# A change to a kernel

A Trainium2 kernel in Tile. Each change is traced through the code before it is run; then its result is given, and at the end why.

## The inputs

From the reference program:

~~~python
D_MODEL = 1024
BATCH = 1
SEQ = 1024
DEPTH = 2
N_MIXERS = 2
EXPAND = 2
D_INNER = EXPAND * D_MODEL
A_CHUNK = 128
A_GROUPS = 8
A_GROUP_DIM = D_INNER // A_GROUPS
B_HEADDIM = 64
B_HEADS = D_INNER // B_HEADDIM
B_GROUPS = 8
B_HEADS_PER_GROUP = B_HEADS // B_GROUPS
B_STATE = 128
B_CONV = 4
B_CHUNK = 128
B_GN = B_GROUPS * B_STATE
B_CONV_DIM = D_INNER + 2 * B_GN
B_IN_DIM = D_INNER + B_CONV_DIM + B_HEADS
N_A_LAYERS = (DEPTH + 1) // N_MIXERS
N_B_LAYERS = DEPTH // N_MIXERS
NORM_EPS = 1e-6
LN_EPS = 1e-5
kernel_name = "hybrid_sgu_ssd_interleaved"
_drawn_inputs = setup_inputs
def setup_inputs(seed: int = 0) -> dict:
    key = jax.random.key(seed)
    ks = jax.random.split(key, 20)
    f32 = jnp.float32
    nA, nB = N_A_LAYERS, N_B_LAYERS
    x = jax.random.normal(ks[0], (BATCH, SEQ, D_MODEL), f32)
    norm_w = 1.0 + 0.02 * jax.random.normal(ks[1], (DEPTH, D_MODEL), f32)
    final_norm_w = 1.0 + 0.02 * jax.random.normal(ks[2], (D_MODEL,), f32)
    a_w_in = jax.random.normal(ks[3], (nA, D_MODEL, 3 * D_INNER), f32) * D_MODEL ** -0.5
    a_ln_w = 1.0 + 0.02 * jax.random.normal(ks[4], (nA, D_INNER), f32)
    a_ln_b = 0.02 * jax.random.normal(ks[5], (nA, D_INNER), f32)
    a_w_s = jax.random.normal(ks[6], (nA, A_GROUPS, A_CHUNK, A_CHUNK), f32) * A_CHUNK ** -0.5
    a_b_s = 1.0 + 0.1 * jax.random.normal(ks[7], (nA, A_GROUPS, A_CHUNK), f32)
    a_w_out = jax.random.normal(ks[8], (nA, D_INNER, D_MODEL), f32) * D_INNER ** -0.5
    b_w_in = jax.random.normal(ks[9], (nB, D_MODEL, B_IN_DIM), f32) * D_MODEL ** -0.5
    b_conv_w = jax.random.normal(ks[10], (nB, B_CONV, B_CONV_DIM), f32) * B_CONV ** -0.5
    b_conv_b = 0.02 * jax.random.normal(ks[11], (nB, B_CONV_DIM), f32)
    dt0 = jnp.exp(jax.random.uniform(ks[12], (nB, B_HEADS), f32, np.log(1e-3), np.log(1e-1)))
    b_dt_bias = dt0 + jnp.log(-jnp.expm1(-dt0))
    b_a_log = jnp.log(jax.random.uniform(ks[13], (nB, B_HEADS), f32, 1.0, 16.0))
    b_d_skip = 1.0 + 0.1 * jax.random.normal(ks[14], (nB, B_HEADS), f32)
    b_norm_w = 1.0 + 0.02 * jax.random.normal(ks[15], (nB, D_INNER), f32)
    b_w_out = jax.random.normal(ks[16], (nB, D_INNER, D_MODEL), f32) * D_INNER ** -0.5
    return {"x": x, "norm_w": norm_w, "final_norm_w": final_norm_w,
            "a_w_in": a_w_in, "a_ln_w": a_ln_w, "a_ln_b": a_ln_b, "a_w_s": a_w_s, "a_b_s": a_b_s,
            "a_w_out": a_w_out,
            "b_w_in": b_w_in, "b_conv_w": b_conv_w, "b_conv_b": b_conv_b, "b_dt_bias": b_dt_bias,
            "b_a_log": b_a_log, "b_d_skip": b_d_skip, "b_norm_w": b_norm_w, "b_w_out": b_w_out}
def setup_inputs(seed=0):
    import zlib
    import numpy as np
    out = dict(_drawn_inputs(seed))
    spreads = {}
    factors = {'final_norm_w': 2.783,
     'a_ln_w': 7.191,
     'a_ln_b': 6.761,
     'b_conv_b': 3.19,
     'b_norm_w': 4.342}
    for name, (base, spread) in spreads.items():
        noise = np.random.default_rng([zlib.crc32(name.encode()), seed]).standard_normal(out[name].shape)
        drawn = base * np.exp(spread * noise) if base else spread * noise
        out[name] = __import__('jax').numpy.asarray(drawn.astype(out[name].dtype))
    for name, factor in factors.items():
        out[name] = (out[name] * factor).astype(out[name].dtype)
    return out
~~~

## The kernel

This version passes the check below. Parts that the changes do not touch are left out, as marked.

~~~python
from contextlib import ExitStack, nullcontext
import concourse.bass as bass
import concourse.tile as tile
from concourse import mybir
from concourse.masks import make_identity
from concourse._compat import with_exitstack
F32 = mybir.dt.float32
F32R = mybir.dt.float32r
AF = mybir.ActivationFunctionType
ALU = mybir.AluOpType
PSUM = bass.MemoryType.PSUM
DRAM = bass.MemoryType.DRAM
P = 128
T = 1024
# ... lines 15 to 19 left out
G = 8
# ... lines 21 to 45 left out
):
# ... lines 47 to 51 left out
    cst = ctx.enter_context(tc.tile_pool(name="cst", bufs=1))
    sb = ctx.enter_context(tc.tile_pool(name="sb", bufs=1))
    psum = ExitStack()
    ctx.enter_context(psum)
    ps = [psum.enter_context(tc.tile_pool(name="ps", bufs=1, space=PSUM))]
    dr = ctx.enter_context(tc.tile_pool(name="dr", bufs=1, space=DRAM))
    def s8(shape, name, dt=F32):
        return sb.tile(shape, dt, name=name, tag="s8", bufs=16)
    def q4(shape, name):
        return sb.tile(shape, F32, name=name, tag="q4", bufs=6)
    def k2(shape, name, dt=F32):
        return sb.tile(shape, dt, name=name, tag="k2", bufs=4)
    def k1(shape, name):
        return sb.tile(shape, F32, name=name, tag="k1", bufs=3)
    def tiny(shape, name):
        return sb.tile(shape, F32, name=name, tag="tiny", bufs=8)
    def wr(shape, name="wr"):
        return sb.tile(shape, F32, name=name, tag="wr", bufs=4)
    def wh(shape):
        return sb.tile(shape, F32R, name="wh", tag="wh", bufs=3)
    def wl(shape):
        return sb.tile(shape, F32R, name="wl", tag="wl", bufs=3)
    def acc(name):
        return ps[0].tile([P, 512], F32, name=name, tag="acc", bufs=6)
    def acc2(name):
        return ps[0].tile([P, 2, 512], F32, name=name, tag="acc2", bufs=2)
    n_sm = [2]
    def sm(name):
        return ps[0].tile([P, 512], F32, name=name, tag="sm", bufs=n_sm[0])
    def new_psum(name):
        psum.close()
        n_sm[0] = 4
        ps[0] = psum.enter_context(tc.tile_pool(name=name, bufs=1, space=PSUM))
    def split(hi, lo, src, eng=None, sign=1.0):
# ... lines 86 to 112 left out
    def rsqrt_b(dst, v, r, n, rows=P):
# ... lines 114 to 120 left out
        nc.vector.tensor_tensor(dst, r, u, ALU.mult)
    def rsqrt(dst, src, scale, eps, n, rows=P):
        v = tiny([P, 8], "rv")[:rows, :n]
        nc.vector.tensor_scalar(v, src, scale, eps, ALU.mult, ALU.add)
        rsqrt_b(dst, v, rsqrt_a(v, n, rows), n, rows)
# ... lines 126 to 139 left out
    class Block:
# ... lines 141 to 147 left out
        def add(self, dst, kh, j):
            o = 0
            for w in self.W(kh, j):
                n = w.shape[1]
                nc.gpsimd.dma_start(out=dst[:, :, o:o + n], in_=w.rearrange("(k p) n -> p k n", p=P),
                                    accum_op=ALU.add)
                o += n
# ... lines 155 to 166 left out
        def fourth(self):
            b21 = self.b[1, 0]
            if self.eng is not None:
# ... lines 170 to 174 left out
        def sums(self):
            if self.t2 is None:
# ... lines 177 to 184 left out
        def prep(self, n, lo=None):
            b = self.b
            if self.eng is not None:
                self.sum_up(n)
            src = {1: b[0, 0], 2: b[1, 0], 4: b[1, 0], 7: b[0, 1], 3: b[1, 1]}.get(n)
            if src is None:
# ... lines 191 to 202 left out
        def mm(self, n, i, post=True, halves=(0, 1)):
            Xh, Xl = self.H[("A11", "A12", "S4", "A22", "S1", "S2", "S3")[n - 1]]
            Y = self.Y[n]
            on = {6: 1, 7: 1, 3: 5}.get(n, n)
# ... lines 207 to 226 left out
        def post(self, n, i, parts=(0, 1)):
# ... lines 228 to 234 left out
            elif n == 4 and a is self.acc[1][i]:
                self.done("C21", i, a, None)
            elif n == 7 and 1 in parts and 4 in self.acc:
                self.done("C21", i, self.acc[4][i], self.u[7][:, i])
            elif n == 5:
                self.done("C22", i, a, self.u[7][:, i])
            elif n == 3:
                self.done("C12", i, a, self.u[6][:, i])
        def run(self, order=(1, 2, 6, 7, 4, 5, 3), behind={}, unit=None, lo=None):
# ... lines 244 to 246 left out
            for n in order:
                if n not in self.Y:
                    self.prep(n, lo)
                for i in range(self.units):
                    if unit is not None:
# ... lines 252 to 255 left out
    v_d = [dr.tile([P, NT, 256], F32, name=f"v_d{g}") for g in range(G)]
    stats = cst.tile([P, NT, G, 6], F32, name="stats")
    def v_block(gp):
        def done(name, i, a, b):
# ... lines 260 to 263 left out
            if b is None:
# ... lines 265 to 267 left out
            t0 = th * 4 + 2 * i
            for q in range(2):
                nc.vector.bn_stats(out=stats[:, t0 + q, g, :], in_=vt[:, q, :])
            (nc.gpsimd if gp else nc.sync).dma_start(out=v_d[g][:, t0:t0 + 2, :], in_=vt)
# ... lines 272 to 275 left out
    prow, prow2 = k1([P, P], "prow"), k1([P, P], "prow2")
    def head():
        blk = v_block(0)
        V, S, G = nc.vector, nc.scalar, nc.gpsimd
        TTv, TTg = V.tensor_tensor, G.tensor_tensor
        rows, F, TP, ss, rs = {}, {}, {}, {}, {}
        def load_x(t, dst):
            nc.sync.dma_start(out=dst, in_=xr[t])
            rows[t] = dst
            F[t] = dst.rearrange("p (h k t) -> p h k t", h=2, k=4)
        def sq(t):
# ... lines 287 to 294 left out
        def rs_b(t):
            r = tiny([P, 8], "rs")
            rsqrt_b(r[:, 0:2], ss[t][:, 0:2], ss[t + 1], 2)
            rs[t], rs[t + 1] = r[:, 0:1], r[:, 1:2]
        def norm(t):
            for kh in (0, 1) if t < 4 else (1, 0):
                xh = rows[t][:, kh * 512:(kh + 1) * 512]
                V.scalar_tensor_tensor(xh, xh, rs[t], nwb[kh], ALU.mult, ALU.mult)
# ... lines 303 to 319 left out
        def yhi(n, src, eng=S.copy):
            blk.Y[n] = (wh([P, 4, 256]), wl([P, 4, 256]))
            eng(out=blk.Y[n][0], in_=src)
        def ylo(n, src, eng=TTv):
# ... lines 324 to 353 left out
        sq(0), sq(1), rs_a(0), rs_b(0), sq(2)
        norm(0), tr(0), norm(1), tr(1)
        hi("A11", 0, TP[0][0]), copy(0, 0), sq(3), hi("A12", 0, TP[0][1])
# ... lines 357 to 363 left out
        blk.mm(1, 0, False), sq(4), blk.post(1, 0), sq(5)
# ... lines 365 to 376 left out
        yhi(4, b[1, 0]), hi("A22", 4, TP[4][1]), copy(4, 1), sq(6), sq(7)
# ... lines 378 to 456 left out
    for gp in range(G // 2):
        if gp == 1:
            second.run((2, 6, 7, 4, 5, 3))
        elif gp:
            v_block(gp).run()
        if gp == 1:
            ws = q4([P, G, P], "ws")
            nc.sync.dma_start(out=ws, in_=a_w_s[0].rearrange("g t s -> t g s"))
            nc.gpsimd.affine_select(out=ws, in_=ws, pattern=[[0, G], [-1, P]], compare_op=ALU.is_ge,
                                    fill=0.0, base=0, channel_multiplier=1)
            bsb = q4([P, G, P], "bsb")
            nc.sync.dma_start(out=bsb, in_=a_b_s[0].rearrange("g t -> (g t)").partition_broadcast(P))
            wcT_d = dr.tile([P, G, P], F32, name="wcT_d")
            addb_d = dr.tile([P, G, 2, P], F32, name="addb_d")
# ... lines 471 to 502 left out
    y_d, tail = [], []
    for g in range(G):
# ... lines 505 to 514 left out
        def done_zu(name, i, a, b):
# ... lines 516 to 518 left out
            if j == 0:
                if b is not None:
# ... lines 521 to 528 left out
            mx = sm("mx")
            for q in range(4):
                nc.tensor.matmul(out=mx[:, q * P:(q + 1) * P], lhsT=v[:, th * 4 + q, m * P:(m + 1) * P],
                                 rhs=mw[:, 0, :], start=True, stop=True)
            tmp = k2([P, 4, P], "mxs")
            nc.vector.scalar_tensor_tensor(
                tmp, mx.rearrange("p (a b) -> p a b", a=4), lnw(c),
                mw[:, 1 + m, :].unsqueeze(1).broadcast_to([P, 4, P]), ALU.mult, ALU.add)
            yv = y[:, m, th * 512:(th + 1) * 512].rearrange("p (a b) -> p a b", a=4)
            nc.vector.scalar_tensor_tensor(yv, tmp, (1.0, -1.0)[th], yv, ALU.mult, ALU.mult)
        y_d.append(dr.tile([P, 2, T], F32, name=f"y_d{g}"))
        store = lambda: nc.gpsimd.dma_start(out=y_d[-1], in_=y)
        blk = Block(HS, lambda kh, j: [a_w_in[kh * 512:(kh + 1) * 512, j * DI + g * 256:j * DI + (g + 1) * 256]],
                    False, done_zu)
        if g < G - 1:
            blk.run(behind={6: normalize})
            for m in range(2):
                for th in range(2):
                    mix(m, th)
            store()
        else:
            blk.run((1, 2, 6, 7, 4, 5), {6: normalize})
    class Out:
        def __init__(self, src, w, scale, res, accs, keep, order):
            self.src, self.w, self.scale, self.res, self.accs, self.keep = src, w, scale, res, accs, keep
            self.order, self.had, self.late, self.raw = order, set(), [], {}
            self.A, self.B, self.ops, self.acc, self.u, self.ss, self.guess = {}, {}, {}, {}, {}, {}, {}
            self.Y3 = []
        def half(self, th, nb):
            return self.u[{(0, 0): "u1", (0, 1): "u2", (1, 0): "c21", (1, 1): "u3"}[th, nb]]
        def row(self, th, tt, nb):
            return self.half(th, nb)[tt]
        def load_a(self, i, kh, c):
            if c % 2 == 0:
                self.A[i, kh, c // 2] = s8([P, 4, 512], "ya")
            raw = self.a(i, kh, c)
            g = 4 * kh + c
            src = self.src[g][:, :, i * 512:(i + 1) * 512]
            if self.scale is None:
                nc.sync.dma_start(out=raw, in_=src)
            else:
                self.raw[i, kh, c] = self.scale(raw, src, g, i)
        def ready(self, i, kh, c):
            if (i, kh, c) in self.raw:
                self.raw.pop((i, kh, c))()
        def wv(self, kh, nb, q):
            r = kh * 1024 + q * 512
            return self.w[r:r + 512, nb * 512:(nb + 1) * 512].rearrange("(k p) n -> p k n", p=P)
        def load_b(self, kh, nb, q):
            t = self.B[kh, nb, q] = s8([P, 4, 512], "wb")
            nc.sync.dma_start(out=t, in_=self.wv(kh, nb, q))
        def b12_plus(self, kh, q):
            t = self.B[0, 1, q]
            nc.scalar.mul(t, t, -1.0)
            nc.gpsimd.dma_start(out=t, in_=self.wv(kh, kh, q), accum_op=ALU.add)
        def a(self, i, kh, c):
            return self.A[i, kh, c // 2][:, 2 * (c % 2):2 * (c % 2) + 2, :]
        def b(self, kh, nb, c):
            return self.B[kh, nb, c // 2][:, 2 * (c % 2):2 * (c % 2) + 2, :]
        def prep(self, n, c):
            if (n, c) in self.ops:
                return
            self.fetch(n, c)
            A, B = self.a, self.b
            (i, j), (k, l) = {1: ((0, 0), (0, 0)), 7: ((0, 0), (0, 1)), 2: ((0, 1), (1, 0)),
                              6: ((0, 0), (0, 0)), 4: ((1, 1), (1, 0)), 5: ((1, 0), (0, 1))}[n]
            x, y = A(i, j, c), B(k, l, c)
            self.ready(i, j, c)
            xh, xl = (sb.tile([P, 2, 512], F32R, name=m, tag="wr", bufs=4) for m in ("xh", "xl"))
            yh, yl = wh([P, 2, 512]), wl([P, 2, 512])
            split(xh, xl, x, sign=-1.0 if n == 6 else 1.0)
            split(yh, yl, y)
            self.ops[n, c] = (xh, xl), (yh, yl)
            if n == 1 and self.scale is None:
                self.add(x, self.src[c][:, :, 512:1024])
                if c % 2:
                    self.b12_plus(1, c // 2)
            elif n == 7:
                self.add(B(0, 0, c), y)
            elif n == 2:
# ... lines 609 to 620 stand in the diff
                    self.b12_plus(0, 1)
                nc.vector.tensor_tensor(out=A(1, 0, c), in0=A(1, 0, c), in1=A(1, 1, c), op=ALU.add)
        def fetch(self, n, c):
            need = {1: (("a", 0, 0), ("b", 0, 0), ("b", 0, 1)), 2: (("a", 0, 1), ("b", 1, 0)), 22: (("a", 1, 1),),
                    4: (("b12", 0, 1), ("a", 1, 0)), 5: (("b", 1, 1),)}.get(n, ())
            for kind, i, k in need:
                self.get(kind, i, k, c)
        def get(self, kind, i, k, c):
            at = kind, i, k, c if kind == "a" else c // 2
            if at not in self.had:
                self.had.add(at)
                (self.load_a if kind == "a" else self.load_b)(*at[1:])
        def product(self, n, hook=None):
            if n in (1, 2, 5):
                self.acc[n] = self.accs(n)
            if n == 4:
                t = s8([P, 4, 512], "u")
                self.u["c21"] = [t[:, k, :] for k in range(4)]
                for i in range(4):
                    nc.sync.dma_start(out=t[:, i, :], in_=self.res(4 + i, 0))
            o = self.acc[n] = self.acc[{7: 1, 6: 1, 4: 1, 3: 5}.get(n, n)]
            more = n not in (1, 2, 5)
            seq = [(m, c) for m in self.order[:6] for c in range(4)]
            now = n != 2 or self.order[1] == 7
            for c in range(4):
                self.prep(n, c)
                at = seq.index((n, c)) + 1
                if at < len(seq):
                    self.prep(*seq[at])
                self.flush()
                if hook is not None:
                    hook(n, c)
                X, Y = self.ops.pop((n, c))
                for i in range(4):
                    for k in range(2):
                        mm3(o[i], [m[:, k, i * P:(i + 1) * P] for m in X], [m[:, k, :] for m in Y],
                            not more and c == 0 and k == 0, c == 3 and k == 1, more)
                    if c == 3 and i and now:
                        self.post(n, i - 1)
                    if c == 3 and i == 3 and now:
                        self.post(n, i)
                    if n == (2 if self.order[1] == 7 else 6) and i == 0:
                        self.add(self.row(0, c, 0), self.res(c, 0))
                    if n == 4 and i == 3:
                        self.add(self.row(1, c, 1), self.res(4 + c, 1))
                    if n == 5 and i == 3:
                        self.add(self.row(0, c, 1), self.res(c, 1))
                    yield
        def prep_last(self, c):
            if c % 2 == 0:
                self.Y3.append((s8([P, 4, 512], "yh", F32R), s8([P, 4, 512], "yl", F32R)))
            s_ = slice(2 * (c % 2), 2 * (c % 2) + 2)
            split(self.Y3[-1][0][:, s_], self.Y3[-1][1][:, s_], self.b(1, 1, c))
        def prep_unit(self, i, eng=None):
            h_, l_ = wh([P, 8, P]), wl([P, 8, P])
            for q in range(2):
                s_ = slice(4 * q, 4 * q + 4)
                split(h_[:, s_], l_[:, s_], self.A[0, 1, q][:, :, i * P:(i + 1) * P], eng)
            self.ops[3, i] = h_, l_
        def last_mm(self, i):
            o = self.acc[3] = self.acc[5]
            Yh, Yl = zip(*self.Y3)
            if (3, i) not in self.ops:
                self.prep_unit(i)
            X = self.ops.pop((3, i))
            for k in range(8):
                mm3(o[i], [m[:, k, :] for m in X], [m[k // 4][:, k % 4, :] for m in (Yh, Yl)],
                    False, k == 7, True)
        def post(self, n, i):
            u, a = self.u, self.acc[n][i]
            if i == 0 and n in (1, 7):
                t = s8([P, 4, 512], "u")
                u["u1" if n == 1 else "u2"] = [t[:, k, :] for k in range(4)]
            if i % 2 == 0 and n == 6:
                t = q4([P, 2, 512], "u")
                u.setdefault("u3", []).extend([t[:, 0, :], t[:, 1, :]])
            if n == 1:
                nc.scalar.copy(out=u["u1"][i], in_=a)
            elif n == 7:
                nc.vector.tensor_tensor(out=u["u2"][i], in0=u["u1"][i], in1=a, op=ALU.subtract)
            elif n == 6:
# ... lines 702 to 712 left out
        def soon(self, n, i, f):
            if i < 3 or n in (5, 3):
                f()
            else:
                self.late.append(f)
        def square(self, th, tt, nb):
# ... lines 719 to 721 left out
            junk = sb.tile([P, 512], mybir.dt.bfloat16, name="junk", tag="k1", bufs=3)
# ... lines 723 to 731 left out
        def rstd_a(self, th, tt):
            ss = self.ss[th, tt]
            nc.vector.scalar_tensor_tensor(ss[:, 2:3], ss[:, 1:2], 1.0 / D, ss[:, 0:1], ALU.mult, ALU.add)
            self.guess[th, tt] = rsqrt_a(ss[:, 2:3], 1)
        def rstd_b(self, th, tt):
            ss = self.ss.pop((th, tt))
            rsqrt_b(ss[:, 3:4], ss[:, 2:3], self.guess.pop((th, tt)), 1)
# ... lines 739 to 747 left out
    def store_h1(th, tt, nb):
        queue = nc.sync if nb else nc.scalar
        queue.dma_start(out=h1_d[th * 4 + tt][:, nb * 512:(nb + 1) * 512], in_=ao.row(th, tt, nb))
    def hook_a(n, c):
        if n == 1:
            ao.fetch(1, min(c + 2, 3))
        elif n == 7:
            ao.fetch(2, c), ao.fetch(22, c)
        elif n in (2, 6, 4):
# ... lines 757 to 765 left out
    def from_a():
# ... lines 767 to 774 left out
        for n in (1, 7, 2, 6, 4):
            for i, _ in enumerate(ao.product(n, hook_a)):
                if n == 1 and i in (0, 2):
                    mix(i // 2, 0)
                    if i == 2:
                        store()
# ... lines 781 to 783 left out
    dtr = k1([P, 256], "dtr")
    z_d = [dr.tile([P, 2, T], F32, name=f"z_d{g}") for g in range(G)]
# ... lines 786 to 789 left out
    def z_block(b):
        wide = 256 if b < 3 else 128
        def done(name, i, a, u):
            th, j = 2 - int(name[1]), int(name[2]) - 1
            zt = k2([P, 512], "zt")
            if u is not None:
# ... lines 796 to 801 left out
            late.append(rest)
# ... lines 803 to 808 left out
    def dt_load():
# ... lines 810 to 814 left out
        w0 = sb.tile([P, 4, 64], F32R, name="wdt", tag="k1", bufs=3)
        split(w0[:, :, 0:32], w0[:, :, 32:64], raw[:, 4:8])
        return [w1[:, 0:4], w0], [w1[:, 0:4], w1[:, 4:8]]
    def dt_mm(th, w):
        pd = sm("pd")
        for kh in range(2):
            X = H2[(("S1", "A22"), ("A11", "A12"))[th][kh]]
            for k in range(4):
                for x_ in X:
                    nc.tensor.matmul(out=pd[0:64, :], lhsT=w[th][kh][:, k, :], rhs=x_[:, k, :],
                                     start=kh + k == 0 and x_ is X[0], stop=kh + k == 4 and x_ is X[1])
# ... lines 826 to 836 left out
    def into_b():
# ... lines 838 to 841 left out
        def norm(th, tt, rs):
            row = nrm[th, tt] = q4([P, D], "nrm")
            for nb in (0, 1) if th else (1, 0):
                cl = slice(nb * 512, (nb + 1) * 512)
                V.scalar_tensor_tensor(row[:, cl], ao.row(th, tt, nb), rs, nwb[:, cl], ALU.mult, ALU.mult)
# ... lines 847 to 893 left out
        def rs(tt):
# ... lines 895 to 917 left out
        norm(0, 0, rs(0))
# ... lines 919 to 925 left out
        norm(0, 1, rs(1))
# ... lines 927 to 933 left out
        norm(0, 2, rs(2))
# ... lines 935 to 938 left out
        norm(0, 3, rs(3))
# ... lines 940 to 999 left out
    V = nc.vector
    cs_d = dr.tile([8, NH, P], F32, name="cs_d")
    ecs_d = dr.tile([NH, T], F32, name="ecs_d")
    def decays():
# ... lines 1004 to 1046 left out
        last = dtw[:, 3, :]
        for j in range(2):
            nc.scalar.copy(out=last[:, j * P:(j + 1) * P],
                           in_=ecs[:, j * P + P - 1:j * P + P].broadcast_to([P, P]))
        for i, src in enumerate((dt, dte, cs, last)):
# ... lines 1052 to 1062 left out
    def convolve():
        finish()
        if todo:
            late.append(todo.pop(0)())
    def conv_ops(dst, src, ch, halo=None):
        n = src.shape[1]
        def tap(s):
            nc.vector.scalar_tensor_tensor(dst[:, s:], src[:, :n - s], convw(3 - s, ch), dst[:, s:],
                                           ALU.mult, ALU.add)
            if halo is not None:
                nc.vector.scalar_tensor_tensor(dst[:, :s], halo[:, 3 - s:3], convw(3 - s, ch), dst[:, :s],
                                               ALU.mult, ALU.add)
        return [lambda: nc.scalar.activation(dst, src, AF.Identity, scale=convw(3, ch), bias=convb(ch)),
                lambda: tap(1), lambda: tap(2), lambda: tap(3)]
    def xbc_block(kind, gs):
        held, halos = {}, {}
# ... lines 1079 to 1084 left out
        def out(th, i, j, src, halo=None):
# ... lines 1086 to 1089 left out
            dst = k2([P, 512], "xc")
            for op in conv_ops(dst, src, (c - DI) // P, halo):
                op()
            def rest():
                nc.scalar.activation(dst, dst, AF.Silu)
                nc.scalar.dma_start(out=xbc_d[g][:, th, m, :], in_=dst)
            return rest
        def done(name, i, a, u):
            th, j = 2 - int(name[1]), int(name[2]) - 1
            if u is not None:
                nc.vector.tensor_tensor(out=u, in0=a, in1=u, op=ALU.add)
                a = u
            if th == 0:
                halo = halos[i, j] = tiny([P, 8], "halo")[:, 0:3]
                nc.vector.tensor_copy(out=halo, in_=a[:, 509:512])
                todo.append(lambda: out(0, i, j, a))
                if (i, j) in held:
                    todo.append(lambda: out(1, i, j, held[i, j], halo))
            elif (i, j) in halos:
                todo.append(lambda: out(1, i, j, a, halos[i, j]))
# ... lines 1110 to 1118 left out
    plain = [g for g in range(G) if g not in SPILT]
    sts = [{} for _ in range(G)]
    queue = []
    def drain(n=1):
        for _ in range(min(n, len(queue))):
            for f in queue.pop(0):
                f()
    def projections():
        seq = [(g, kind) for g in plain for kind in ("x", "bc")] + [(G - 1, "z")]
# ... lines 1128 to 1142 left out
        def push(g, kind, m, a):
            if m == 0:
                sts[g][kind] = s8([P, 2, T], kind)
            if kind == "z":
                queue.append([lambda: nc.scalar.activation(sts[g][kind][:, m, :], a.rearrange("p a b -> p (a b)"),
# ... lines 1148 to 1150 left out
            n = len(queue)
            ops = [[o] for o in ops]
            if queue:
                queue[-1] += ops.pop(0)
            queue.extend(ops)
            if m == 1:
                queue.append([lambda: nc.scalar.activation(sts[g][kind], sts[g][kind], AF.Silu)])
            return len(queue) - n
# ... lines 1159 to 1164 left out
        last = 0
        for i, (g, kind) in enumerate(seq):
            for m in range(2):
                drain(len(queue) - last)
                ab = acc2("ab")
                for kh in range(2):
                    for th in (1, 0):
                        for k in range(4):
                            mm3(ab[:, th, :], [w[:, k, m * P:(m + 1) * P] for w in W[i, kh]],
                                [h_[:, k, :] for h_ in H2[f"A{2 - th}{kh + 1}"]], kh == 0 and k == 0,
                                kh == 1 and k == 3)
                            if (kh, th, k) == (1, 0, 3):
                                last = push(g, kind, m, ab)
# ... lines 1178 to 1181 left out
                    elif (m, kh) == (1, 0):
                        prep(i + 1, 1)
    pj = projections()
    def blocks():
# ... lines 1186 to 1193 left out
        def unit(b, n, i):
# ... lines 1195 to 1197 left out
            if b is bs[-1]:
                if n in (1, 6, 7):
                    late.append(todo.pop(0)())
            elif next(small, 0) == 0 and todo and (turn[0] % 2 or len(todo) > 3):
                late.append(todo.pop(0)())
            b.mm(n, i, b is not bs[-1] or n != 5)
            if b is bs[-1] and n == 7:
# ... lines 1205 to 1207 left out
        for at, (k, n) in enumerate(seq[1:], 1):
            b, nxt = bs[k], bs[k + 1] if k + 1 < len(bs) else None
            if at + 1 < len(seq):
                k2_, n2 = seq[at + 1]
# ... lines 1212 to 1215 left out
            if nxt is not None:
                if n == 1 or at == 1:
# ... lines 1218 to 1220 left out
                elif n == 7:
                    nxt.sums_a()
                elif n == 5:
                    nxt.load(1, 0)
                    nxt.sums_b()
                elif n == 4:
                    nxt.load(1, 1)
            elif n == 6:
                next(pj)
            elif n == 5:
                next(a21)
            elif n == 4:
# ... lines 1233 to 1246 left out
    ss_d = dr.tile([G, T], F32, name="ss_d")
    rs_d = dr.tile([G, T], F32, name="rs_d")
    def prefetch(g, th):
# ... lines 1250 to 1254 left out
        if g < G - 1:
# ... lines 1256 to 1261 left out
    class Scan:
        def __init__(self, g, eng):
            self.g, self.st, self.eng = g, sts[g], eng
            self.wl, self.tp, self.cw, self.ps, self.state = {}, {}, {}, {}, {}
            if g < G - 1:
                gd.append(dr.tile([P, 2, T], F32, name=f"g_d{g}"))
            else:
                gd.append(self.st["x"])
# ... lines 1270 to 1273 left out
        def z(self, c, n=1):
            if self.g == G - 1:
# ... lines 1276 to 1282 left out
            tp = self.tp[c] = sm("tp")
            for i, m in enumerate((0, 1, 2)):
                nc.tensor.transpose(out=tp[:, i * P:(i + 1) * P], in_=self.x(m, c), identity=ident)
            nc.tensor.matmul(out=tp[:, 384:512], lhsT=self.x(2, c), rhs=self.x(3, c), start=True, stop=True)
        def decay(self, c):
            wl = self.wl[c]
            for j in range(4):
                nc.scalar.activation(wl[:, j, :], wl[:, j, :], AF.Relu, scale=-1.0,
                                     bias=tokc(2, c, self.g)[:, j:j + 1])
            nc.scalar.activation(wl, wl, AF.Exp, scale=-1.0)
        def tokens(self, c):
            g, tp = self.g, self.tp.pop(c)
            w = self.cw[c] = q4([P, 1024], "cw")
            xdt, xdw = (w[:, i * 256:(i + 1) * 256].rearrange("p (h d) -> p h d", h=4) for i in range(2))
            V.tensor_tensor(out=xdt, in0=tp[:, 0:256].rearrange("p (h d) -> p h d", h=4),
                            in1=tokc(0, c, g).unsqueeze(2).broadcast_to([P, 4, 64]), op=ALU.mult)
            V.tensor_tensor(out=w[:, 640:768], in0=tp[:, 384:512], in1=mask, op=ALU.mult)
            if c < 7:
                nc.scalar.copy(out=w[:, 512:640], in_=tp[:, 256:384])
                nc.gpsimd.tensor_tensor(out=xdw, in0=xdt,
                                        in1=tokc(1, c, g).unsqueeze(2).broadcast_to([P, 4, 64]), op=ALU.mult)
        def weights(self, c):
            wl = self.wl[c]
            V.tensor_tensor(out=wl, in0=wl, in1=self.cw[c][:, 640:768].unsqueeze(1).broadcast_to([P, 4, P]),
                            op=ALU.mult)
        def pe_b(self, c, ends=None):
            w, wl = self.cw[c], self.wl.pop(c)
            yy = sm("yy")
            for j in range(4):
                pt, f = j // 2, j % 2
                nc.tensor.matmul(out=yy[f * 64:(f + 1) * 64, pt * P:(pt + 1) * P], lhsT=w[:, j * 64:(j + 1) * 64],
                                 rhs=wl[:, j, :], start=True, stop=True)
            if c > 0:
                for pt in range(2):
                    nc.tensor.matmul(out=yy[:, 256 + pt * P:384 + pt * P],
                                     lhsT=self.state[c - 1][:, pt * P:(pt + 1) * P], rhs=self.x(3, c),
                                     start=True, stop=True)
            sp = None
            if c < 7 or ends is not None:
                sp = sm("sp")
            if c < 7:
                nc.tensor.matmul(out=sp[:, 0:256], lhsT=w[:, 512:640], rhs=w[:, 256:512], start=True, stop=True)
            if ends is not None:
                ends.sum_b(sp[:, 256:512])
            self.ps[c] = yy, sp
        def carry(self, c):
            if 0 < c < 7:
                s_ = self.state[c] = k1([P, 256], "state")
                db = tok_of["decb"][:, c * NH + 4 * self.g:c * NH + 4 * self.g + 4]
                self.eng.tensor_tensor(out=s_.rearrange("p (h d) -> p h d", h=4),
                                       in0=self.state[c - 1].rearrange("p (h d) -> p h d", h=4),
                                       in1=db.unsqueeze(2).broadcast_to([P, 4, 64]), op=ALU.mult)
        def update(self, c):
            if c == 0:
                self.state[0] = k1([P, 256], "state")
                V.tensor_copy(out=self.state[0], in_=self.ps[0][1][:, 0:256])
            elif c < 7:
                V.tensor_tensor(out=self.state[c], in0=self.ps[c][1][:, 0:256], in1=self.state[c], op=ALU.add)
        def y(self, c):
            if self.g == G - 1:
                return self.z(c)
            return self.cw[c][:, 768:1024].rearrange("p (m l) -> p m l", m=2)
        def out(self, c):
            yy, t2 = self.ps.pop(c)[0], self.y(c)
            if c > 0:
                t1 = k1([P, 2, P], "t1")
                V.tensor_tensor(out=t1, in0=yy[:, 256:512].rearrange("p (m l) -> p m l", m=2),
                                in1=self.st["ze", c // 4][:, 2:4, c % 4 * P:c % 4 * P + P], op=ALU.mult)
            for pt in range(2):
                V.scalar_tensor_tensor(t2[:, pt, :], self.x(pt, c), dsk[:, 2 * self.g + pt:2 * self.g + pt + 1],
                                       yy[:, pt * P:(pt + 1) * P], ALU.mult, ALU.add)
            if c > 0:
                self.eng.tensor_tensor(out=t2, in0=t2, in1=t1, op=ALU.add)
        def gate(self, c):
            if self.g < G - 1:
                self.eng.tensor_tensor(out=self.z(c), in0=self.z(c), in1=self.y(c), op=ALU.mult)
            self.cw.pop(c)
        def gate_half(self, th):
            y = self.z(4 * th, 4)
            V.tensor_tensor(out=y, in0=y, in1=self.st["z"][:, :, th * 512:(th + 1) * 512], op=ALU.mult)
# ... lines 1363 to 1380 stand in the diff
            nc.sync.dma_start(out=ss_d[self.g, th * 512:(th + 1) * 512].rearrange("(h t) -> h t", h=2),
                              in_=self.sr[0:65:64])
    def group_rstd(g, t0, n):
        c = n // P
        sv = tiny([P, 8], "sv")[:, 0:c]
        nc.sync.dma_start(out=sv, in_=ss_d[g, t0:t0 + n].rearrange("(p c) -> p c", c=c))
        got = []
        def guess():
            nc.vector.tensor_scalar(sv, sv, 1.0 / 256, NORM_EPS, ALU.mult, ALU.add)
            got.append(rsqrt_a(sv, c))
# ... lines 1391 to 1398 stand in the diff
            n = min(2 - g % 2, G - 1 - g) or 1
            t = q4([P, 2, 512], "rb")
            nc.sync.dma_start(out=t[:, 0:n], in_=rs_d[g:g + n, th * 512:(th + 1) * 512].partition_broadcast(P))
            for k in range(n):
                rbs[g + k, th] = t[:, k]
        return rbs[g, th]
    def gscale(raw, src, g, th):
        rb = weights(g, th)
        if g < G - 1:
            nc.sync.dma_start(out=raw, in_=src)
            src = raw
        def scale():
            for m in range(2):
                V.scalar_tensor_tensor(raw[:, m, :], src[:, m, :], bnw(2 * g + m, th), rb, ALU.mult, ALU.mult)
        return scale
    outr = out.rearrange("(c p) d -> c p d", p=P)
    def accs_b(n):
        if n == 1:
            return [t[:, i, :] for t in [acc2("bo") for _ in range(2)] for i in range(2)]
        return [sm("bo") for _ in range(4)]
    bo = Out(gd, b_w_out, gscale, lambda t, nb: h1_d[t][:, nb * 512:(nb + 1) * 512], accs_b, False,
             (1, 2, 7, 6, 4, 5, 3))
    end = {}
    def hook_b(n, c):
        last, get = end["scan"], bo.get
        at = n, c
        if at == (1, 0):
            for k in (2, 3):
                get("a", 0, 0, k)
            get("b", 0, 0, 2)
            for k in (0, 1):
# ... lines 1430 to 1451 stand in the diff
            elif c == 1:
                get("a", 0, 1, 3)
            elif c == 2:
                get("a", 1, 1, 0), get("a", 1, 1, 1)
            if c % 2 == 0:
                bo.b12_plus(1, c // 2)
            bo.ready(1, 0, c)
            bo.add(bo.a(0, 0, c), bo.a(1, 0, c))
        elif n == 7:
            if c == 0:
                get("a", 1, 1, 2), get("a", 1, 1, 3)
            bo.ready(1, 1, c)
            bo.sums(2, c)
        elif n == 6:
            bo.sums(6, c)
            if c % 2 == 0:
                get("b12", 0, 1, c)
            if c == 0:
                end["fnwb"] = q4([P, D], "fnwb")
                nc.sync.dma_start(out=end["fnwb"], in_=final_norm_w.partition_broadcast(P))
            elif c == 3:
                bo.b12_plus(0, 0)
        elif n == 4:
            bo.sums(4, c)
            bo.post(2, c)
            if c % 2:
                get("b", 1, 1, c - 1)
        elif n == 5:
            bo.prep_last(c)
            if c < 2:
                weigh_left(c)
            if c == 3:
                bo.prep_unit(0)
    def finish_b(th, tt, rs):
        l, r = bo.row(th, tt, 0), bo.row(th, tt, 1)
        nc.scalar.activation(l, l, AF.Identity, scale=rs)
        nc.sync.dma_start(out=outr[th * 4 + tt][:, 0:512], in_=l)
        nc.vector.scalar_tensor_tensor(r, r, rs, end["fnwb"][:, 512:], ALU.mult, ALU.mult)
        nc.sync.dma_start(out=outr[th * 4 + tt][:, 512:], in_=r)
    def weigh_left(th):
        for tt in range(4):
            r = bo.row(th, tt, 0)
# ... lines 1494 to 1500 stand in the diff
            yield from pj
            yield from bo.product(1, hook_b)
        fl = fill()
        def project(upto):
            while ran[0] < upto:
                next(fl, None)
                ran[0] += 1
# ... lines 1508 to 1514 stand in the diff
                if g not in scan:
                    scan[g] = Scan(g, nc.gpsimd)
                getattr(scan[g], f)(c, *a)
        prefetch(0, 0)
        project(AHEAD // 2 + 1)
        while todo or late:
            convolve()
        for n in range(2):
            at("load", n)
        drain(1)
        for n in range(2):
            at("decay", n)
        drain(len(queue))
        at("pe_a", 0), at("tokens", 0), at("weights", 0)
        drain(len(queue))
        project(AHEAD)
        at("pe_a", 1), at("tokens", 1), at("weights", 1)
        at("load", 2)
        for n, (g, c) in enumerate(chunks):
            if n == M + 3:
                drain(len(queue))
            elif n == N - 6:
# ... lines 1537 to 1547 stand in the diff
            at("out", n)
            if n > 0:
                at("weights", n + 1)
            at("decay", n + 2)
            at("carry", n + 1)
            at("tokens", n + 2)
            at("gate", n)
# ... lines 1555 to 1583 stand in the diff
        for n in (2, 7, 6, 4, 5):
            for _ in bo.product(n, hook_b):
                pass
        bo.prep_unit(1)
        r1 = bo.rstd_half(1)
        for tt in range(4):
            bo.last_mm(tt)
            if 0 < tt < 3:
                bo.prep_unit(tt + 1)
            if tt:
                bo.post(3, tt - 1)
                bo.rstd_a(0, tt - 1)
            finish_b(1, tt, r1[:, tt:tt + 1])
            if tt:
                finish_b(0, tt - 1, bo.rstd_b(0, tt - 1))
        bo.post(3, 3)
        bo.rstd_a(0, 3)
        finish_b(0, 3, bo.rstd_b(0, 3))
    with tc.manual_schedule():
        scans()
        into_end()
_INS = ['x', 'norm_w', 'final_norm_w', 'a_w_in', 'a_ln_w', 'a_ln_b', 'a_w_s', 'a_b_s', 'a_w_out', 'b_w_in',
        'b_conv_w', 'b_conv_b', 'b_dt_bias', 'b_a_log', 'b_d_skip', 'b_norm_w', 'b_w_out']
_OUTS = [((1, 1024, 1024), 'float32')]
def kernel(**inputs):
    import numpy as _np
    import concourse.bacc as _bacc
    import concourse.tile as _tile
    from concourse import mybir as _mybir
    from concourse.bass_utils import run_bass_kernel_spmd as _run
    nc = _bacc.Bacc("TRN2", target_bir_lowering=False, num_devices=1)
    arrays, args = {}, []
    for name in _INS:
        a = _np.ascontiguousarray(inputs[name])
        arrays[f"in_{name}_dram"] = a
        args.append(nc.dram_tensor(f"in_{name}_dram", a.shape, _mybir.dt.from_np(a.dtype), kind="ExternalInput").ap())
    for i, (shape, dtype) in enumerate(_OUTS):
        dt = _mybir.dt.from_np(_np.dtype(dtype))
        args.append(nc.dram_tensor(f"out_{i}_dram", shape, dt, kind="ExternalOutput").ap())
    with _tile.TileContext(nc) as tc:
        kernel_body(tc, *args)
    r = _run(nc, [arrays], core_ids=[0])
    got = tuple(r.results[0][f"out_{i}_dram"] for i in range(len(_OUTS)))
    return got[0]
~~~

## The check

Each version is built for the chip and then run in the instruction-level simulator with its race detector on. The run must end, and the outputs must be finite and agree with the reference within bounds. A version can fail by a data race, a semaphore race, a deadlock, NaN or inf, wrong values, a read of memory that it has not written, or a refusal by the build. The simulator fills memory that was never written with NaN and refuses most reads of bytes that still belong to an earlier tile. Tile gives a tile its slot at its first write; tiles of one tag take their slots in the order in which the code first writes them, while other ready work may be reordered; a deadlock over slots is found when the kernel is built.

## Change 1, to the kernel above

~~~diff
--- before.py
+++ after.py
@@ -609,12 +609,14 @@
                 nc.scalar.mul(y, y, -1.0)
         def add(self, dst, src):
             nc.gpsimd.dma_start(out=dst, in_=src, accum_op=ALU.add)
+        def plus(self, dst, src):
+            nc.vector.tensor_tensor(out=dst, in0=dst, in1=src, op=ALU.add)
         def sums(self, n, c):
             A, B = self.a, self.b
             if n == 2:
-                self.add(A(0, 0, c), A(1, 1, c))
+                (self.add if self.scale is None else self.plus)(A(0, 0, c), A(1, 1, c))
             elif n == 6:
-                self.add(B(1, 0, c), B(0, 0, c))
+                (self.add if self.scale is None else self.plus)(B(1, 0, c), B(0, 0, c))
                 self.add(A(0, 1, c), A(0, 0, c))
             elif n == 4:
                 if c == 1:
@@ -1363,18 +1365,18 @@
         def squares(self, th):
             sq = self.sq = q4([P, 2, 512], "gsq")
             nc.scalar.activation(sq, self.z(4 * th, 4), AF.Square)
+        def store(self, th):
             if self.g < G - 1:
                 nc.sync.dma_start(out=gd[self.g][:, :, th * 512:(th + 1) * 512], in_=self.z(4 * th, 4))
         def sum_a(self):
             nc.gpsimd.tensor_tensor(out=self.sq[:, 0, :], in0=self.sq[:, 0, :], in1=self.sq[:, 1, :], op=ALU.add)
-        def sum_b(self, pr=None):
+        def sum_b(self, pr=None, n=1):
             pr = sm("pr") if pr is None else pr
-            n = 1 if self.g < G - 1 else 2
             for m in range(n):
                 for h in range(2):
                     nc.tensor.matmul(out=pr[h * 64:h * 64 + 1, 0:256], lhsT=ones[:, 0:1],
                                      rhs=self.sq[:, m, h * 256:(h + 1) * 256], start=m == 0, stop=m == n - 1)
-            self.sr = sb.tile([P, 256], F32, name="srow", tag="k1", bufs=3)
+            self.sr = self.sq[:, 1, 0:256]
             for h in range(2):
                 nc.scalar.copy(out=self.sr[h * 64:h * 64 + 1], in_=pr[h * 64:h * 64 + 1, 0:256])
         def sum_c(self, th):
@@ -1391,8 +1393,10 @@
         def tail():
             rv = tiny([P, 8], "rvv")[:, 0:c]
             rsqrt_b(rv, sv, got[0], c)
-            nc.sync.dma_start(out=rs_d[g, t0:t0 + n].rearrange("(p c) -> p c", c=c), in_=rv)
-        return guess, tail
+            got.append(rv)
+        def put():
+            nc.sync.dma_start(out=rs_d[g, t0:t0 + n].rearrange("(p c) -> p c", c=c), in_=got[1])
+        return guess, tail, put
     rbs = {}
     def weights(g, th):
         if (g, th) not in rbs:
@@ -1430,22 +1434,23 @@
                 get("a", 0, 1, k)
             get("b", 1, 0, 0)
         elif at == (1, 1):
-            get("a", 0, 1, 2), get("b", 1, 0, 2)
-            last.sum_b(), last.sum_c(0), last.squares(1)
+            get("b", 1, 0, 2)
         elif at == (1, 2):
-            last.sum_b(), last.sum_c(1)
-            end["half"] = [group_rstd(G - 1, 0, 512)]
             for k in (0, 1):
                 get("a", 1, 0, k)
             get("b", 0, 1, 0)
         elif at == (1, 3):
-            end["half"][0][0]()
-            end["half"].append(group_rstd(G - 1, 512, 512))
+            end["half"][0][1](), end["half"][0][2]()
+            last.sum_b(n=2), last.sum_c(1)
+            get("a", 0, 1, 2)
         elif n == 2:
-            if c < 2:
-                end["half"][c][1]()
+            if c == 1:
+                end["half"].append(group_rstd(G - 1, 512, 512))
+            elif c == 2:
+                end["half"][1][0]()
+            elif c == 3:
+                end["half"][1][1](), end["half"][1][2]()
             if c == 0:
-                end["half"][1][0]()
                 for k in (2, 3):
                     get("a", 1, 0, k)
                 get("b", 0, 1, 2)
@@ -1494,7 +1499,7 @@
             nc.vector.tensor_tensor(out=r, in0=r, in1=end["fnwb"][:, 0:512], op=ALU.mult)
     def scans():
         chunks = [(g, c) for g in range(G) for c in range(8)]
-        N, M = len(chunks), 50
+        N, M, FILL = len(chunks), 50, 28
         scan, rs, ran = {}, {}, [0]
         total = 32 * len(plain)
         def fill():
@@ -1508,7 +1513,7 @@
         def want(at):
             if at < M:
                 return AHEAD + (total - AHEAD) * at // M
-            return total + 20 * (at - M) // (N - M)
+            return total + FILL * (at - M) // (N - M)
         def at(f, n, *a):
             if 0 <= n < N:
                 g, c = chunks[n]
@@ -1537,11 +1542,12 @@
                 end["scan"] = scan[G - 1]
                 for k in range(2):
                     bo.get("a", 0, 0, k)
+            elif n == N - 7:
                 bo.get("b", 0, 0, 0)
-            elif n == N - 4:
+            elif n == N - 5:
                 bo.prep(1, 0)
             p = g if c >= 4 else g - 1
-            at("pe_b", n, scan[p] if c % 4 == 3 and 0 <= p < G - 1 else None)
+            at("pe_b", n, scan[p] if c % 4 == 3 and p >= 0 else None)
             project(want(n + .5))
             at("pe_a", n + 2)
             at("update", n)
@@ -1555,29 +1561,36 @@
             drain()
             at("load", n + 3)
             th = 0 if c >= 4 else 1
-            if 0 <= p < G - 1:
+            if p >= 0:
                 sc = scan[p]
                 if c % 4 == 0:
+                    if p == G - 1:
+                        sc.gate_half(th)
                     sc.squares(th)
                 elif c % 4 == 1:
+                    sc.store(th)
                     sc.sum_a()
-                elif c % 4 == 3:
-                    sc.sum_c(th)
+            if c % 4 == 0 and n >= 8:
+                scan[g - 1].sum_c(1 - th)
             if g > 0:
-                if c == 4:
+                if c == 5:
                     rs[g] = group_rstd(g - 1, 0, T)
                 elif c == 6:
                     rs[g][0]()
                 elif c == 7:
                     rs[g][1]()
-            if c == 0:
+            if c == 0 and g > 1:
+                rs[g - 1][2]()
+            if c == 1:
                 prefetch(g, 1)
-            if c == 4 and g < G - 1:
+            if c == 5 and g < G - 1:
                 prefetch(g + 1, 0)
             project(want(n + 1))
-        drain(len(queue))
         sc = scan[G - 1]
-        sc.gate_half(0), sc.gate_half(1), sc.squares(0)
+        sc.sum_c(0), rs[G - 1][2]()
+        sc.gate_half(1), sc.squares(1)
+        end["half"] = [group_rstd(G - 1, 0, 512)]
+        end["half"][0][0]()
         for _ in fl:
             pass
     def into_end():
~~~

### Trace

**Step 1, the hunks.**
- `plus` is new: a VectorE add. `sums(2)` and `sums(6)` use it when `scale` is set, on s8 views.
- `squares` loses its store, which becomes `store(th)`. `sum_b` takes `n` as an argument, and `self.sr` becomes a view in the q4 tile `gsq` instead of a k1 tile.
- `group_rstd` splits off `put`.
- `hook_b` moves the last group's statistics and `get("a", 0, 1, 2)`.
- `FILL` is 28 where 20 stood. The b load moves to n=57, `prep(1, 0)` to n=59.
- The loop now handles p=7, runs `sum_c` one chunk later, delays `group_rstd` and both prefetches by one, and drops the final drain.

**Step 2, `plus`.** Both operands are float32 SBUF views `[P, 2, 512]` starting at partition 0, so they are legal for VectorE and start in one quadrant. `hook_b` at n=7 calls `bo.ready(1, 1, c)` before `bo.sums(2, c)`, so `A(1, 1, c)` is already scaled. In `sums(6)` the VectorE add precedes `self.add(A(0, 1, c), A(0, 0, c))`, which uses other tiles. The layer-A object has `scale` None and keeps the DMA. The arithmetic is unchanged.

**Step 3, `sr` inside `sq`.** Does the copy destroy data still needed? For n=1, `sum_a` has folded half 1 into half 0, and the matmuls read only `sq[:, 0, ...]`. For n=2 all four matmuls are emitted before the two `nc.scalar.copy` calls that write rows 0 and 64 of half 1. Tile sees overlapping accesses to one tile and orders them. ScalarE may write SBUF; the DMA reads exactly rows 0 and 64.

**Step 4, PSUM flags.** At c=3 the sums go to `sp[:, 256:512]` after the complete matmul into `sp[:, 0:256]`. The Trainium skill's page PSUM — Partial Sum Buffer says that `first_mm` clears bits and not data. For n=2, h=0 and h=1 write different quadrants, so the second start leaves the first group's bits alone. At n=63 (c=7) `sp` exists because `ends` is given.

**Step 5, which `sq` and `sr`.** First trip: n=4 squares scan 0 half 0, n=5 stores and runs `sum_a`, n=7 runs `sum_b`. At n=8, `squares(1)` rebinds `sq` but not `sr`, then `scan[0].sum_c(0)` sends the old `sr`. At n=11 `sum_b` makes the new `sr`, and n=12 runs `scan[0].sum_c(1)`. The read in `group_rstd(0, 0, T)` follows at n=13. Last trip: n=60 `gate_half(0)` and `squares(0)`, n=61 `sum_a`, n=63 `sum_b`, after the loop `sum_c(0)`, then `squares(1)`. Every half is sent once.

**Step 6, the `put` order.** `rs[g-1][2]()` runs at c=0 for g>1: group 0's result is put at n=16, group 5's at n=56, group 6's after the loop. `hook_b` (1, 0) asks for groups 2 to 5 no earlier than n=58. Group 6 is asked for first by `get("a", 0, 1, 2)` at (1, 3). Group 7's first half is put at (1, 3) and read through `get("a", 0, 1, 3)` at (2, 1). Its second half is put at (2, 3) and read at (7, 0). `prep(2, 2)` runs in step (2, 1), after its tile was fetched at (1, 3). All reads come after writes.

**Step 7, does the fill run too far?** `want(58)` is total+16, `want(58.5)` total+17, `want(64)` total+28. `product(1)` yields 16 times, and its 13th resumption calls hook (1, 3), which needs `end["half"]`, set after the loop. Its first needs `end["scan"]`, set at n=58. With 16 steps for each projection entry, x and bc would take 32 for each plain group, matching `total`, and z would add 16. If the projections take total+16 resumptions, the product begins at total+17, just after `end["scan"]`, and its 13th falls at total+29, beyond the loop. The yields of `projections`, and some of the resumptions in the blocks, are in left-out lines, so the exact count cannot be formed.

**Step 8, `prep(1, 0)` at n=59.** If the product had already begun at n=58, `ops[1, 0]` would be popped and this call would make a second copy, needing two more `wr` slots beside four live ones. A deadlock could follow if the matmuls still to read (1, 0) were held behind this call's writes. If the product begins after n=59, the call is an ordinary early preparation. This hangs on the same unseen yield count and remains an open risk.

**Step 9, z before `gate_half(0)`.** The read of `st["z"]` is now at n=60 instead of after a full drain. With the faster fill, z's second half is pushed near n=58, and `drain()` at n=58, 59 and 60 emits one entry each before the gate. Under the count of step 7 both activations are emitted. The faster `FILL` is what makes this hold.

**Step 10, q4 slots, six.** After the gate at n=60 the live tiles are cw 61 and 62, scan 6's and scan 7's `gsq`, and at most two `rb`: six. `sum_c(1)` then frees one. At n=61 `tokens(63)` gives cw 61, 62, 63, one `gsq` and two `rb`: six again. After the loop the cw tiles are gone. At n=8 cw 9 and 10 and two `gsq` make four. It fits.

**Step 11, prefetch and store.** `prefetch(g, 1)` at c=1 precedes `pe_a` of chunk 4, called at c=2; `prefetch(g + 1, 0)` at c=5 precedes `pe_a` of chunk 0 at c=6. `load(n + 3)` now comes just before each prefetch; its body is left out. `store(1)` stands before `prefetch(g, 1)` in the same trip, so the old tile's last reader still comes first.

**Step 12, weighing.** Data flow, operand rules and slots close. The open place is the fill count around `end["scan"]`, `end["half"]` and `prep(1, 0)`; a miss would show in the build as a deadlock or a missing key. The riskiest new access is `gate_half(0)` reading z at n=60, closed as far as printed by `drain()` and `FILL` = 28. The forecast is a pass, with that reservation.

Verdict before the run: it passes the check (chance of passing: 71 in 100).

### Result

The version passed the check.

## Why change 1 passed

A near version deadlocked:

~~~text
DeadlockException: Deadlock detected!
Tile ze_10644 (needed by I-10645, InstDMACopy from kernel.py::1258) is waiting for a slot of tag 's8' of pool 'sb' (bufs=16); all of that tag's slots are held by bc_10146, hh_5552, hh_5554, hh_5719, hh_8139, hl_5553, hl_5555, hl_5720, hl_8140, tk_6438, x_10552, x_9743, xbc_10412, xbc_10642, ze_10177, ze_10414.
If the tiles on a line above must be live at the same time, raise bufs= for their tag or give some of them another tag.
  line 1635, in kernel: with _tile.TileContext(nc) as tc:
~~~

From that version to this one:

~~~diff
--- before.py
+++ after.py
@@ -1435,5 +1435,5 @@
             get("b", 1, 0, 0)
         elif at == (1, 1):
-            get("a", 0, 1, 2), get("b", 1, 0, 2)
+            get("b", 1, 0, 2)
         elif at == (1, 2):
             for k in (0, 1):
@@ -1443,4 +1443,5 @@
             end["half"][0][1](), end["half"][0][2]()
             last.sum_b(n=2), last.sum_c(1)
+            get("a", 0, 1, 2)
         elif n == 2:
             if c == 1:
@@ -1581,7 +1582,7 @@
             if c == 0 and g > 1:
                 rs[g - 1][2]()
-            if c == 0:
+            if c == 1:
                 prefetch(g, 1)
-            if c == 4 and g < G - 1:
+            if c == 5 and g < G - 1:
                 prefetch(g + 1, 0)
             project(want(n + 1))
~~~

The s8 tag was closest to breaking. A group's z half is gated in `ze`, and this change moves its last reader: `store(th)`, the DMA into `gd`, now runs at `c % 4 == 1`, one chunk after `squares(th)`.

The near version called `prefetch(g, 1)` at c=0 and `prefetch(g + 1, 0)` at c=4. Each asks for a new `ze` one trip before the store that frees the older one.

Its message fits. The load at I-10645 needs `ze_10644` while `ze_10177`, `ze_10414`, `xbc_10412`, `xbc_10642` and twelve others fill all 16 slots. Likely `ze_10177` is the finished half waiting for its store and `ze_10414` the half in use; the message does not say which prefetch call it was.

Under `tc.manual_schedule()` the load stands ahead of that store, so the slot cannot come free. Here `if c == 1:` and `if c == 5 and g < G - 1:` place each prefetch after `sc.store(th)` in the same trip, and still before `pe_a` reads the new half at c=2 or c=6.

In the kernel before the change, the store was part of `squares`, at c=0 or c=4, ahead of the prefetch in that trip.

The other differing hunk moves `get("a", 0, 1, 2)` from step (1, 1) to (1, 3). That call's s8 tile is a `ya`, and no `ya` is among the 16 holders, so the message does not point at it.

The rule comes from the message and the code: under `tc.manual_schedule()`, when all of a tag's slots are held, one of them must be released by work that does not stand behind the write that needs it on the same engine.

On a chip. No chip run of this version is shown, and a pass in the simulator leaves that open.

The trace in hindsight. The forecast was right. Step 11 decided it: "`store(1)` stands before `prefetch(g, 1)` in the same trip, so the old tile's last reader still comes first". It gave only that half; `store(0)` before `prefetch(g + 1, 0)` at c=5 is the twin. Step 12 says slots close, yet only q4 was counted and s8 never was; it also ranked `gate_half(0)` as riskiest, while the near run points at s8. Steps 7 to 9 rested on left-out yields in `projections`. The pass settles that no missing `end` key, second `prep(1, 0)` or late z breaks this version; the exact fill count stays unseen.

To carry over. When a store that is a tile's last reader moves later in a manually scheduled loop, check each load on the same queue that reuses that tag's slots: when no other slot can come free, it must be issued after the store, yet before its own first reader.
